# A change to a kernel

A Trainium2 kernel in raw Bass. Each change is traced through the code before it is run; then its result is given, and at the end why.

## The inputs

From the reference program:

~~~python
D_MODEL = 1024
BATCH = 1
SEQ = 1024
DEPTH = 1
CHUNK = 64
HEAD_DIM = 64
PLE_DIM = 256
EPS = 1e-6
A_HEADS = 8
A_KV_HEADS = 2
A_GROUP = A_HEADS // A_KV_HEADS
A_WINDOW = 128
A_BAND_CHUNKS = A_WINDOW // CHUNK
A_WIDTH = A_HEADS * HEAD_DIM
A_QKV = (A_HEADS + 2 * A_KV_HEADS) * HEAD_DIM
B_HEADS = 16
B_HEAD_DIM = 64
B_WIDTH = B_HEADS * B_HEAD_DIM
B_GROUPS = 2
B_STATE = 128
B_CONV = 4
B_XBC = B_WIDTH + 2 * B_GROUPS * B_STATE
B_IN = B_WIDTH + B_XBC + B_HEADS
C_HEADS = 8
C_WIDTH = C_HEADS * HEAD_DIM
C_LEFT_CHUNKS = 8
C_BAND_CHUNKS = C_LEFT_CHUNKS + 1
C_REL_FUTURE = CHUNK - 1
C_REL_PAST = 256
C_REL_SIZE = C_REL_FUTURE + C_REL_PAST + 1
C_QKV = 3 * C_WIDTH
MIX_WIDTH = A_WIDTH + B_WIDTH + C_WIDTH
IN_WIDTH = A_QKV + B_IN + C_QKV
PEER_HEADS = 8
PEER_KEYS = 128
PEER_EXPERTS = PEER_KEYS * PEER_KEYS
PEER_KEY_DIM = 256
PEER_TOPK = 16
PEER_TOKEN_BLOCK = 128
kernel_name = "hybrid_stream_swa_ssd_chunkrel_peer"
~~~

The reference program's inputs, by name, type and shape:

~~~text
x: float32 [1, 1024, 1024]
p: float32 [1, 1, 1024, 256]
mix_norm: float32 [1, 1024]
w_in: float32 [1, 1024, 4880]
a_q_norm: float32 [1, 64]
a_k_norm: float32 [1, 64]
a_sinks: float32 [1, 8]
a_out_norm: float32 [1, 512]
b_conv_w: float32 [1, 4, 1536]
b_conv_b: float32 [1, 1536]
b_dt_bias: float32 [1, 16]
b_a_log: float32 [1, 16]
b_d: float32 [1, 16]
b_out_norm: float32 [1, 1024]
c_q_norm: float32 [1, 64]
c_k_norm: float32 [1, 64]
c_rel_bias: float32 [1, 8, 320]
c_out_norm: float32 [1, 512]
w_out: float32 [1, 2048, 1024]
ffn_norm: float32 [1, 1024]
peer_w_query: float32 [1, 1024, 2048]
peer_sub_keys: float32 [1, 8, 2, 128, 128]
peer_u: float32 [1, 16384, 1024]
peer_v: float32 [1, 16384, 1024]
ple_norm: float32 [1, 1024]
ple_w_gate: float32 [1, 1024, 1024]
ple_w_proj: float32 [1, 256, 1024]
~~~

## The kernel

This version passes the check below. Parts that the changes do not touch are left out, as marked.

~~~python
from contextlib import ExitStack
import numpy as np
import concourse.bass as bass
from concourse import mybir
F32 = mybir.dt.float32
U32 = mybir.dt.uint32
ALU = mybir.AluOpType
ACT = mybir.ActivationFunctionType
AX = mybir.AxisListType
P = 128
SEQ, D = 1024, 1024
TILES = SEQ // P
# ... lines 13 to 16 left out
A_HEADS, A_KV = 8, 2
A_WIDTH, A_QKV = 512, 768
A_PAIRS = A_HEADS // 2
# ... lines 20 to 30 left out
PH, PK, PKD, TOPK = 8, 128, 256, 16
KK = PH * TOPK
GT = 2
GROUPS = TILES // GT
NG = GT * P
RW, UNIT, WCH = 3, 512, 4
RU, RV, Q = 7, 9, 4
STEPS = P // Q
MORE_U, MORE_V = 4, 4
KEPT = 2
GROW_U, GROW_V = 735, 693
# ... lines 42 to 44 left out
SEG_PARTS = 4
# ... lines 46 to 48 left out
LAST = TILES - 1
QUERY_UNITS = 4
LATER = dict(PE=0, ACT=0, DVE=0, SP=0)
PROJECTED = ("aq", "ck", "cq", "cv")
U_AKV, U_P, U_X, U_Z, U_O, U_Q, UNITS = 0, 1, 9, 15, 19, 27, 35
CONSTS = dict(mix_gain=DCH, out_gain=16, ple_gain=DCH, qk_gain=4, sink=A_HEADS, rows=3 * B_HEADS, taps=XCH * B_CONV, conv_bias=XCH,
# ... lines 55 to 62 left out
def blend(*lists):
    at = [((i + 0.5) / len(steps), n, i) for n, steps in enumerate(lists) for i in range(len(steps))]
    return [lists[n][i] for _, n, i in sorted(at)]
def half_of(half):
    return slice(half * 512, (half + 1) * 512)
def tiles_of(g):
    return range(g * GT, g * GT + GT)
def c_items(g, half):
    return [(half * 4 + i, t) for i in range(4) for t in tiles_of(g)]
def c_keys(t):
    return range(max(0, t - C_BAND + 1), t + 1)
def c_units(g, half):
    units = [[]]
    for n, (_, t) in enumerate(c_items(g, half)):
        for k in c_keys(t):
            if len(units[-1]) == 4 or (units[-1] and n - units[-1][0][0] > 1):
                units.append([])
            units[-1].append((n, k))
    return units
def a_steps(g):
    pairs = [(t, p) for t in tiles_of(g) for p in range(A_PAIRS)]
    out = [("a_s", *pairs[0]), ("a_s", *pairs[1]), ("a_t", *pairs[0])]
# ... lines 85 to 90 stand in the diff
        if i + 1 < len(pairs):
            out.append(("a_t", *pairs[i + 1]))
    return out
def project(g, unit):
    return [("p", g, unit, half) for half in range(2)]
def projected_steps(g):
# ... lines 97 to 105 stand in the diff
        items, units = c_items(g, half), c_units(g, half)
        out += [("c_s", g, half, 0), ("c_s", g, half, 1)]
        ahead = 2
        for u, parts in enumerate(units):
            out.append(("c_u", g, half, u))
            for n, k in parts:
                if k == items[n][1] and ahead < len(items):
                    out.append(("c_s", g, half, ahead))
                    ahead += 1
            if u:
                out.append(("c_v", g, half, u - 1))
# ... lines 117 to 127 stand in the diff
def scan_steps(t):
    halves = lambda kind: [(kind, t, c) for c in range(B_GROUPS)]
    sums = [("b_seg", t)] if t < GT else [("b_seg", t, i) for i in range(SEG_PARTS)]
    return sums + halves("b_turn") + [("b_cb", t)] + halves("b_off") + halves("b_diag") + halves("b_state")
def o_order(g):
    if g:
        return [(c, part) for c in range(2) for part in range(4)]
    return [(c, first + i) for first in (0, 2) for c in range(2) for i in range(2)]
def o_steps(g):
    return [("o", g, c, part) for c, part in o_order(g)]
def query_steps(g, units):
    out = []
    for u in units:
        out += project(g, f"q{u}")
# ... lines 142 to 149 stand in the diff
    first, second = (scan_steps(t) for t in tiles_of(g))
    gates = [("z_gate", t) for t in tiles_of(g)]
    turned = [[("y_t", "b", t, half) for half in range(2)] for t in tiles_of(g)]
    mixed = [("y_t", which, t, 0) for which in "ac" for t in tiles_of(g)]
    if g == 0:
        beside = blend([[step] for step in c[2:]], [silu + z[1:2], first[:1] + z[2:3]])
        out += bias + c[:2] + z[:1] + [step for steps in beside for step in steps] + [("y_n", g)] + z[3:] + mixed
        out += first[1:4] + second[:1] + first[4:6] + o[:1] + first[6:] + [("z_silu", g)] + gates[:1]
        out += second[1:4] + [("b_n", 0, 1)] + second[4:6] + o[1:2] + second[6:] + gates[1:] + [("b_n", 1, 1)]
# ... lines 159 to 161 left out
        out += turned[0] + turned[1] + o + [("n2", g * GT, GT)]
    if g == 0:
        return out
    return out + [("n2_t", t, half) for t in tiles_of(g) for half in range(2)] + [("hold", g * GT)]
def first_queries():
    turned, product = ([[(kind, t, half) for half in range(2)] for t in tiles_of(0)] for kind in ("n2_t", "p1"))
    keyed = [[("q_t", t, 0), ("q_s", t, 0)] for t in tiles_of(0)]
    return turned[0] + [("n2", 1, 1)] + product[0] + turned[1] + keyed[0] + product[1] + keyed[1]
def through_hbm(t):
# ... lines 171 to 177 stand in the diff
    t, h, s = n // KK, n // TOPK % PH, n % TOPK
    out = [("slot", n)]
    k = n // TOPK + 2
    if 2 <= k < TILES * PH and 2 <= s <= 12 and s % 2 == 0:
# ... lines 182 to 188 stand in the diff
    if t < LAST and h == 6 and s == 8 and through_hbm(t + 1):
        out.append(("un_in", t + 1))
    if n < SEQ and n % PART == PART - 1:
        out.append(("gelu", n // PART))
    if t < LAST and h == PH - 1 and s == TOPK - 1:
        out.append(("un", t + 1))
    if PART < n <= SEQ + 1 and n % PART == 1:
        out.append(("weigh", n // PART - 1))
    done = n - P - BEHIND
    if done % P == 0 and done >= 0:
        out.append(("add", done // P))
    row = n + 3 - BEHIND
    if 0 <= row < SEQ and row % (EDGE * Q) == 0:
        out.append(("spread", row // (EDGE * Q)))
# ... lines 203 to 219 left out
def beside_slots():
    todo = {}
    def put(n, step):
        todo.setdefault(n, []).append(step)
# ... lines 224 to 226 left out
    for g, (begin, end) in zip(range(1, GROUPS), FRONT_SPANS):
        steps = front_steps(g) + query_steps(g, range(QUERY_UNITS))
        cost = np.cumsum([PACE.get(st[0], 0.2) for st in steps])
        n, first, last = begin, slot_time(begin), slot_time(end)
# ... lines 231 to 235 left out
    for m in range(TILES * PARTS):
# ... lines 237 to 244 left out
def whole_program(later):
    out, todo = before_slots(), beside_slots()
    for n in range(SLOTS):
        out += slot_steps(n) + todo.get(n - later, [])
# ... lines 249 to 256 left out
class Bank:
    def __init__(self, place, before, waits, begin, done):
        self.place, self.n, self.waits, self.begin, self.done = place, before, waits, begin, done
class BankPlan:
    def __init__(self):
        self.filled, self.copied, self.banks, self.used = {}, {}, {}, {}
        self.last, self.held, self.turn = {}, {}, 0
    def take(self, key, pool, width, copies, counted=True, hold=False):
        free = [b for b in pool if b not in self.held.values()]
        places = [(b,) for b in free] if width == 1 else [(b, b + 1) for b in free if b % 2 == 0 and b + 1 in free]
        place = min(places, key=lambda banks: (max(self.used.get(b, -1) for b in banks), banks))
        name = "b" + "".join(str(b) for b in place)
        waits = sorted({self.last[b] for b in place if b in self.last})
        begin = self.copied.get(name, 0)
        self.banks[key] = Bank(name, self.filled.get(name, 0), waits, begin, begin + copies)
        self.filled[name] = self.filled.get(name, 0) + counted
        self.copied[name] = begin + copies
        self.turn += 1
        for b in place:
            self.last[b] = (name, begin + copies)
            self.used[b] = self.turn
            if hold:
                self.held[key, b] = b
    def release(self, key):
        for held in [h for h in self.held if h[0] == key]:
            self.turn += 1
            self.used[self.held.pop(held)] = self.turn
def plan_banks():
    plan = BankPlan()
    copies_of = dict(akv=3, aq=2, ck=2, cq=2, cv=1)
    singles = dict(n1_t=1, a_k=GT, a_turn=1, c_turn=1, a_t=1, c_u=1, x=3, z=1, dt=1, b_turn=2, b_cb=2, b_off=1, b_diag=1,
# ... lines 288 to 293 left out
    for n, step in order:
        kind, *at = step
        vacated = vacated or step == ("n1", 1) or kind == "p1"
# ... lines 297 to 303 left out
        elif kind == "p":
            g, unit, half = at
            for lt in range(GT):
                if half == 0 or unit == "akv":
                    plan.take(("p", g, unit, lt), pool, 1, copies_of.get(unit, 1), hold=True)
# ... lines 309 to 311 left out
        elif kind == "zh":
            g, u, half = at
            for t in tiles_of(g):
                if half == 0:
                    plan.take(("z", t, u), pool, 1, 1, hold=True)
            for t in tiles_of(g):
# ... lines 318 to 327 left out
        elif kind in ("a_s", "c_s"):
            plan.take(step, pool, 2, 2 if kind == "a_s" else 1)
        elif kind == "b_seg" and at[0] >= GT:
            plan.take(step, pool, 1, 1)
        elif kind == "cs":
            plan.take(step, pool, 1, 4 if at[0] else 5)
        elif kind == "a_v" and at[1] == 0:
            plan.take(("a_out", at[0]), pool, 1, 1, counted=False, hold=True)
        elif kind == "a_o":
            plan.release(("a_out", at[0]))
        elif kind == "c_v" and at[2] == 0:
# ... lines 339 to 341 left out
        elif kind in ("g_mm", "g_ple") and at[1] == 0:
            plan.take((kind, at[0]), pool, 2, 1, hold=(kind == "g_ple" and at[0] == LAST))
        elif kind in singles:
            t = at[1] if kind == "y_t" else at[0]
            plan.take(step, pool, 1, 4 if kind in ("n1_t", "y_t", "g_t") and by_scalar(kind, t) else singles[kind])
# ... lines 347 to 353 left out
class Trunk:
    def __init__(self, nc, ctx, io):
# ... lines 356 to 359 left out
        self.bank = plan.banks
        program = whole_program(0)
        self.sq_no = {at: n for n, at in enumerate((g, unit, lt) for g in range(GROUPS) for unit in ("akv", "aq", "ck", "cq") for lt in range(GT))}
        self.pv_no = ordinals(program, "a_v", "c_v")
        self.root_no = ordinals(program, "root")
        self.half_no = {st: n for n, st in enumerate(st for st in program if (st[0] == "p" and st[3] == 0) or st == ("p1", GT - 1, 0) or (st[0] == "o" and st[3] < 3) or (st[0] == "zh" and st[3] == 0))}
        self.ps = ctx.enter_context(nc.psum_tensor("ps", [P, 8, 512], F32))
# ... lines 367 to 394 left out
        self.cs = sb("cs", [P, HB])
# ... lines 396 to 462 left out
        self.rs = sb("rs", [P, TILES])
        self.spread = sb("spread", [P, 32 + 2 * EDGE * Q * 32])
        self.wT = sb("wT", [P, PART])
        self.scores = sb("scores", [P, 2, PH, 2 * PK])
# ... lines 467 to 488 left out
        self.after = dram("after", (SEQ, D))
# ... lines 490 to 496 left out
        for g in range(GROUPS):
            t = g * GT + GT - 1
            ends = ([("p", g, "akv", 1)] + [("p", g, unit, half) for unit in PROJECTED for half in range(2)]
                    + [("x", g, 2 * j + 1) for j in range(6)] + [("zh", g, u, half) if g else ("z", t, u) for u in range(2) for half in range(2)]
                    + o_steps(g) + [("p", g, f"q{u}", half) if g or u else ("p1", GT - 1, half) for u in range(QUERY_UNITS) for half in range(2)])
            for i, step in enumerate(ends):
                self.block_end.setdefault(step, []).append(g * UNITS + i)
        sem = lambda name: ctx.enter_context(nc.semaphore(name))
        used = sorted({b.place for b in self.bank.values()})
        self.filled = {p: sem(f"filled_{p}") for p in used}
# ... lines 507 to 514 left out
        (self.consts_in, self.row_in, self.tile_here, self.tile_held, self.h_out, self.scores_taken, self.consts_made, self.a_dist, self.ext_made,
# ... lines 516 to 519 left out
         self.raw_full, self.conv_full, self.silu_full, self.dt_soft, self.dt_exp, self.dt_done, self.dtA_full, self.tables_full,
# ... lines 521 to 524 left out
         self.stored) = (sem(name) for name in (
# ... lines 526 to 530 left out
            "raw_full conv_full silu_full dt_soft dt_exp dt_done dtA_full tables_full "
# ... lines 532 to 536 left out
    def const_parts(self):
        at, parts = 0, []
        for n in CONSTS.values():
            parts.append(self.consts[:, at:at + n])
            at += n
        return parts
    def u_slot(self, n):
        if n < GROW_U:
            return self.u_ring[:, n % RU, :], self.u_in[n % RU], n // RU * 16 + 16
        turn, slot = divmod(n - GROW_U, RU + MORE_U)
        if slot < MORE_U:
            return self.u_more[slot], self.u_in[RU + slot], turn * 16 + 16
        return self.u_ring[:, slot - MORE_U, :], self.u_in[slot - MORE_U], (GROW_U // RU + turn) * 16 + 16
# ... lines 550 to 566 left out
    def v_slot(self, n):
        if n < GROW_V:
            return self.v_ring[:, n % RV, :], self.v_in[n % RV], n // RV * 16 + 16
        turn, slot = divmod(n - GROW_V, RV + MORE_V)
        if slot < MORE_V:
            return self.v_more[:, slot, :], self.v_in[RV + slot], turn * 16 + 16
        return self.v_ring[:, slot - MORE_V, :], self.v_in[slot - MORE_V], (GROW_V // RV + turn) * 16 + 16
def sync_program(nc, sp, k, io):
# ... lines 575 to 578 left out
    def filled(key):
        b = k.bank[key]
        sp.wait_ge(k.filled[b.place], b.n + 1)
# ... lines 582 to 602 left out
    def begin():
# ... lines 604 to 626 left out
        for lt in range(GT):
# ... lines 628 to 631 left out
    def keep_tiles(g):
        for t in filter(through_hbm, tiles_of(g)):
            sp.wait_ge(k.un_full, t + 1)
            sp.dma_start(rows(k.stream, t), k.h_of(t)).then_inc(k.h_out, 16)
        if g + 1 < GROUPS:
            for lt in range(GT):
                filled(("o", g, 1, lt))
            for t in tiles_of(g + 1):
# ... lines 640 to 652 left out
        for lt in range(GT):
# ... lines 654 to 670 left out
        for half in range(2):
            sp.wait_ge(k.g_done, t + 1 + half)
            sp.dma_start(rows(k.out, t)[:, half_of(half)], k.hg[:, t % 2, half_of(half)]).then_inc(k.stored, 16)
    begin()
    for step in whole_program(LATER["SP"]):
        kind, *at = step
        if step == ("p", 0, "aq", 1):
            keep_bias_rows()
        elif step == ("p", 0, "ck", 1):
# ... lines 680 to 682 left out
        elif kind == "c_bias":
            g, i = at
            copied(("a_s", g * GT + GT - 1, A_PAIRS - 1))
            sp.wait_ge(k.skew_cut, 16 * 2 * C_HEADS)
            load_c_bias(g, i)
        elif kind == "c_s":
# ... lines 689 to 693 left out
        elif step == ("cs", 0):
# ... lines 695 to 714 left out
        for u in k.block_end.get(step, ()):
            if u + RW < GROUPS * UNITS:
                load_block(u + RW)
    sp.wait_ge(k.stored, 16 * (TILES + 1))
# ... lines 719 to 739 left out
        for lt in range(GT):
# ... lines 741 to 752 left out
        row, here, _ = k.u_slot(n)
# ... lines 754 to 765 left out
        row, here, _ = k.v_slot(n)
# ... lines 767 to 774 left out
def scalar_program(nc, act, k):
    chain = Chain(act, k.act_link)
    act_fn = nc.scalar.activation
    def filled(key):
        b = k.bank[key]
        act.wait_ge(k.filled[b.place], b.n + 1)
        return b, k.place[b.place], k.copied[b.place]
# ... lines 782 to 784 left out
    def root(mean, width):
        return act_fn(mean, mean, ACT.Sqrt, bias=k.eps[:, 0:1], scale=1.0 / width)
    def n1(g):
        if g >= 2:
            act.wait_ge(k.tile_held, g - 1)
            act.wait_ge(k.h_out, 16 * (g - 1))
        if g == 0:
            chain.link(act_fn(k.ms[:, 0:1], k.eps[:], ACT.Sqrt, bias=k.eps[:, 0:1], scale=1.0))
        for lt in range(GT):
            act.wait_ge(k.x_here[lt], 16 * (g + 1))
# ... lines 795 to 800 stand in the diff
    def a_bias(g):
        if g == 0:
            act.wait_ge(k.a_dist, 2)
        else:
            b = k.bank["q_s", g * GT - 1, QUERY_UNITS - 1]
            act.wait_ge(k.filled[b.place], b.n + 1)
        act.wait_ge(k.xn_full, GT * (g + 1))
        for i in range(A_HEADS):
            slope = float(np.float32(2.0 ** (-8.0 * (i + 1) / A_HEADS)))
# ... lines 810 to 815 left out
    def project(g, unit, half):
        if half == 0:
            return
        for lt, t in enumerate(tiles_of(g)):
            _, ps, copied_ = filled(("p", g, unit, lt))
            if unit == "akv":
# ... lines 822 to 824 left out
            elif unit == "aq":
# ... lines 826 to 830 left out
            elif unit in ("ck", "cq"):
# ... lines 832 to 839 left out
    def head_roots(g, kind):
        last = k.sq_no[g, "aq" if kind == "a" else kind, GT - 1]
        act.wait_ge(k.sq_sum, last + 1)
        at, n = dict(a=(0, 20), ck=(20, 16), cq=(36, 16))[kind]
        root(k.hm[:, at:at + n], HD).then_inc(k.rooted, 1)
    def gains():
        act.wait_ge(k.qk_ready, 2)
    def a_k(g):
        if g == 0:
            gains()
        _, ps, copied_ = filled(("a_k", g))
        for lt, t in enumerate(tiles_of(g)):
            act_fn(k.kT_a[:, t % 3, :], ps[:, lt * P:(lt + 1) * P], ACT.Copy, scale=k.qk_gain[:, 1:2]).then_inc(copied_, 1)
    def a_turn(t):
        _, ps, copied_ = filled(("a_turn", t))
        lt = t % GT
        act_fn(k.qT_a[:, :, lt * P:(lt + 1) * P], ps.rearrange("p (a n) -> p a n", n=P), ACT.Copy, scale=k.qk_gain[:, 0:1]).then_inc(copied_, 1)
    def c_turn(t, kind):
        _, ps, copied_ = filled(("c_turn", t, kind))
        lt = t % GT
        dst, gain = ((k.kT_c[:, :, t % 6, :], k.qk_gain[:, 3:4]) if kind == "ck" else
                     (k.qT_c[:, :, lt * P:(lt + 1) * P], k.qk_gain[:, 2:3]))
        act_fn(dst, ps.rearrange("p (a n) -> p a n", n=P), ACT.Copy, scale=gain).then_inc(copied_, 1)
    def a_s(t, p):
        o, lt = t * A_PAIRS + p, t % GT
        n = min(t + 1, 2) * P
        copied(("a_s", t, p))
        for side in range(2):
            i = p + 4 * side
            part = k.a_logits[:, o % 2, side, 0:n]
            act_fn(part, part, ACT.Exp, bias=k.a_neg[:, lt, i:i + 1], scale=-1.0, accum_out=k.a_sum[:, lt, i:i + 1]).then_inc(k.a_p_full, 1)
# ... lines 871 to 877 stand in the diff
    def c_s(g, half, n):
        i, t = c_items(g, half)[n]
        o, lt = (g * 2 + half) * 8 + n, t % GT
        copied(("c_s", g, half, n))
        part = k.c_logits[:, o % 2, 0:len(c_keys(t)) * P]
        act_fn(part, part, ACT.Exp, bias=k.c_neg[:, lt, i:i + 1], scale=-1.0, accum_out=k.c_sum[:, lt, i:i + 1]).then_inc(k.c_p_full, 1)
    def x_copy(g, c):
        _, ps, copied_ = filled(("x", g, c))
        o = g * XCH + c
# ... lines 887 to 901 left out
    def dt_soft(g):
# ... lines 903 to 905 left out
        act.wait_ge(k.dt_soft, g + 1)
        chain.link(act_fn(k.soft[:, 1, :], k.soft[:, 1, :], ACT.Exp, scale=-1.0))
        act_fn(k.soft[:, 1, :], k.soft[:, 1, :], ACT.Ln, bias=1.0).then_inc(k.dt_exp, 1)
    def cs(g):
        b, ps, copied_ = filled(("cs", g))
        n = GT * B_HEADS
        act_fn(k.cs[:], ps[:, 0:n], ACT.Copy).then_inc(copied_, 1)
# ... lines 913 to 919 left out
        _, ps, copied_ = filled(("z", t, u))
        act_fn(k.z_of(t // GT)[:, t % GT, u * UNIT:(u + 1) * UNIT], ps, ACT.Copy).then_inc(copied_, 1)
    def y_n(g):
# ... lines 923 to 929 left out
        root(k.ms[:, 2:6], 512).then_inc(k.yn_root, 1)
# ... lines 931 to 933 left out
    def b_seg_part(t, i):
        g, lt = divmod(t, GT)
        b, ps, copied_ = filled(("b_seg", t, i))
        if i == 0 and lt == 0:
            act.wait_ge(k.pv_done, k.pv_no["c_v", g, 1, len(c_units(g, 1)) - 1] + 1)
# ... lines 939 to 941 left out
        for j in range(heads):
            hd = i * heads + j
            at = lt * B_HEADS + hd
            last = act_fn(k.seg[:, hd, :], ps[:, j * P:(j + 1) * P], ACT.Relu, bias=k.cs[:, at:at + 1], scale=-1.0)
# ... lines 946 to 949 left out
    def b_seg(t):
        act.wait_ge(k.seg1_in if t else k.seg0_in, 16)
        lt, seg = t % GT, k.seg_of(t)
        for hd in range(B_HEADS):
            at = lt * B_HEADS + hd
            last = act_fn(seg[:, hd, :], seg[:, hd, :], ACT.Relu, bias=k.cs[:, at:at + 1], scale=-1.0)
# ... lines 956 to 960 left out
            cols = slice(j * HD, (j + 1) * HD)
            last = act_fn(dst[:, cols], ps[:, cols], ACT.Copy, scale=table[:, at + j:at + j + 1])
        return last
    def b_turn(t, c):
        b, ps, copied_ = filled(("b_turn", t, c))
        copied(("y_t", "b", t - GT, 1))
        act.wait_ge(copied_, b.begin + 1)
        scale_heads(k.y_b[:, t % GT, c * B_HALF:(c + 1) * B_HALF], ps, k.rows[:, 2, :], c * 8).then_inc(copied_, 1)
    def b_off(t, c):
# ... lines 970 to 976 stand in the diff
            for u in range(2):
                copied(("z", t, u))
        act_fn(k.z_of(g), k.z_of(g), ACT.Silu).then_inc(k.z_full, 1)
    def b_n(t, n):
        act.wait_ge(k.gated, t + n)
        if t >= GT:
            act.wait_ge(k.bn_full, t)
        at = 6 + t % GT
        for i in range(n):
            lt = t % GT + i
            chain.link(act_fn(k.z_of(t // GT)[:, lt, :], k.y_b[:, lt, :], ACT.Square, accum_out=k.ms[:, at + i:at + i + 1]))
        root(k.ms[:, at:at + n], B_WIDTH).then_inc(k.bn_root, 1)
# ... lines 989 to 992 left out
    def n2(t, n):
        g = t // GT
        for lt in range(t % GT, t % GT + n):
# ... lines 996 to 998 left out
        root(k.rs[:, t:t + n], D).then_inc(k.n2_root, 1)
# ... lines 1000 to 1004 left out
        _, ps, copied_ = filled(("n2_t", t, half))
        lt = t % GT
        act_fn(k.uT[:, 4 * half:4 * half + 4, lt * P:(lt + 1) * P], ps.rearrange("p (c n) -> p c n", n=P), ACT.Copy).then_inc(copied_, 1)
    def q_t(t, u):
        _, ps, copied_ = filled(("q_t", t, u))
        act_fn(k.qT[:, t % GT, :], ps, ACT.Copy).then_inc(copied_, 1)
    def q_s(t, u):
        _, ps, copied_ = filled(("q_s", t, u))
        if t >= 2:
            act.wait_ge(k.scores_taken, (t - 2) * PH + 2 * u + 2)
# ... lines 1015 to 1025 left out
        _, ps, copied_ = filled(("w_turn", m))
        act_fn(k.wT[:], ps[:, 0:PART], ACT.Copy).then_inc(copied_, 1)
    def rows_of_values(m):
        _, ps, copied_ = filled(("rows", m))
# ... lines 1030 to 1034 left out
        _, ps, copied_ = filled(key)
        for c in range(4):
            act_fn(dst[:, c, :], ps[:, c * P:(c + 1) * P], ACT.Copy, scale=gains[:, c:c + 1]).then_inc(copied_, 1)
    def n1_t(t, half):
        four = slice(4 * half, 4 * half + 4)
        copy_scaled(("n1_t", t, half), k.uT[:, four, t % GT * P:(t % GT + 1) * P], k.mix_gain[:, four])
    def y_t(which, t, half):
        at = dict(a=0, b=4 + 4 * half, c=12)[which]
# ... lines 1043 to 1057 left out
    def g_root(t):
# ... lines 1059 to 1062 left out
        else:
            act.wait_ge(k.sum_full, TILES + 1)
# ... lines 1065 to 1067 left out
        root(k.g_ms[:, 0:1], D).then_inc(k.g_root, 1)
    def g_p(t):
        _, ps, copied_ = filled(("g_p", t))
        act_fn(k.p_T, ps[:, 0:PLE].rearrange("p (c n) -> p c n", n=P), ACT.Copy).then_inc(copied_, 1)
    def g_sig(t):
        b, ps, copied_ = filled(("g_mm", t))
        act.wait_ge(k.g_rs, t + 1)
        if t:
            act.wait_ge(k.g_done, t)
        if t < LAST:
            act_fn(k.gate, ps, ACT.Sigmoid, scale=k.g_ms[:, 0:1]).then_inc(copied_, 1)
            return
        for half in range(2):
            act.wait_ge(k.filled[b.place], b.n + 1 + half)
            act_fn(k.gate[:, half_of(half)], ps[:, half_of(half)], ACT.Sigmoid, scale=k.g_ms[:, 0:1]).then_inc(copied_, 1)
    act.wait_ge(k.consts_made, 6)
    for step in whole_program(LATER["ACT"]):
# ... lines 1085 to 1090 stand in the diff
        elif kind == "p":
            project(*at)
        elif kind == "root":
            head_roots(*at)
        elif kind == "a_k":
            a_k(*at)
        elif kind == "a_turn":
            a_turn(*at)
        elif kind == "c_turn":
            c_turn(*at)
        elif kind == "a_s":
# ... lines 1102 to 1109 stand in the diff
            copy_turned(step, k.pv_no["c_v", at[0], at[1], at[2]], len(c_units(at[0], at[1])[at[2]]))
        elif kind == "x":
            x_copy(*at)
        elif kind == "x_silu":
            x_silu(*at)
        elif kind == "dt_soft":
            dt_soft(*at)
        elif kind == "cs":
            cs(*at)
        elif kind == "z":
            z(*at)
        elif kind == "zh":
            g, u, half = at
            if half:
                for t in tiles_of(g):
# ... lines 1125 to 1133 left out
        elif kind == "b_cb":
            b_cb(*at)
# ... lines 1136 to 1153 left out
        elif kind == "n1_t" and by_scalar("n1_t", at[0]):
            n1_t(*at)
# ... lines 1156 to 1171 left out
def vector_program(nc, dve, k):
# ... lines 1173 to 1178 left out
    def filled(key):
        b = k.bank[key]
        dve.wait_ge(k.filled[b.place], b.n + 1)
        return b, k.place[b.place], k.copied[b.place]
# ... lines 1183 to 1210 left out
    def n1_t(t, half):
        if t == 0 and half == 0:
            dve.wait_ge(k.consts_in, 16)
        _, ps, copied_ = filled(("n1_t", t, half))
        lt = t % GT
        tt(k.uT[:, 4 * half:4 * half + 4, lt * P:(lt + 1) * P], ps.rearrange("p (c n) -> p c n", n=P),
           k.mix_gain[:, 4 * half:4 * half + 4].unsqueeze(2).broadcast_to([P, 4, P]), ALU.mult).then_inc(copied_, 1)
    def square_sums(g, unit):
        for lt in range(GT):
            b = k.bank["p", g, unit, lt]
            at, n = dict(akv=(lt * 10 + 8, 2), aq=(lt * 10, 8), ck=(20 + lt * 8, 8), cq=(36 + lt * 8, 8))[unit]
            dve.wait_ge(k.copied[b.place], b.begin + 1)
            o = k.sq_no[g, unit, lt]
            nc.vector.tensor_reduce(k.hm[:, at:at + n], heads(k.sq[:, o % 2, 0:n * HD]), axis=AX.X, op=ALU.add).then_inc(k.sq_sum, 1)
    def head_roots(g, kind):
        dve.wait_ge(k.rooted, k.root_no["root", g, kind] + 1)
        at, n = dict(a=(0, 20), ck=(20, 16), cq=(36, 16))[kind]
        chain.link(nc.vector.reciprocal(k.hm[:, at:at + n], k.hm[:, at:at + n]))
        for lt in range(GT):
            if kind == "a":
                for unit in ("akv", "aq"):
# ... lines 1232 to 1241 left out
    def a_s(t, p):
        _, ps, copied_ = filled(("a_s", t, p))
        o, (g, lt) = t * A_PAIRS + p, divmod(t, GT)
        if o == 0:
            dve.wait_ge(k.ext_out, 32)
            dve.wait_ge(k.sink_turned, 1)
        if lt == 0 and p == 0:
            dve.wait_ge(k.a_bias_full, A_HEADS * (g + 1))
        n = min(t + 1, 2) * P
        for side in range(2):
            i = p + 4 * side
# ... lines 1253 to 1263 stand in the diff
        chain.link(tt(total, total, k.a_sink[:, lt, :], ALU.add))
        chain.link(nc.vector.reciprocal(total, total))
        dve.wait_ge(k.pv_done, k.pv_no["a_v", t, A_PAIRS - 1] + 1)
        b = k.bank["a_out", t]
        tt(heads(k.y_a[:, lt, :]), heads(k.place[b.place]), spread_heads(total, A_HEADS), ALU.mult).then_inc(k.copied[b.place], 1)
    def far_bias(g, i):
        copied(("a_s", g * GT + GT - 1, A_PAIRS - 1))
        far = k.c_bias[:, i, 0:C_FAR]
        chain.link(nc.vector.memset(far, 0.0))
        nc.vector.memset(far[CHUNK:P, 0:CHUNK], -NEG).then_inc(k.far_made, 1)
    def c_s(g, half, no):
        _, ps, copied_ = filled(("c_s", g, half, no))
# ... lines 1276 to 1278 left out
        o, lt, n = (g * 2 + half) * 8 + no, t % GT, len(c_keys(t)) * P
# ... lines 1280 to 1283 left out
    def c_o(g, half):
# ... lines 1285 to 1287 left out
        dve.wait_ge(k.pv_done, k.pv_no["c_v", g, half, len(c_units(g, half)) - 1] + 1)
        b = k.bank["c_out", g, half]
        for lt in range(GT):
# ... lines 1291 to 1299 left out
            if j < B_CONV - 2:
                chain.link(ins)
        ins.then_inc(k.conv_full, 1)
    def dt(g):
        _, ps, copied_ = filled(("dt", g))
        if g == 0:
            dve.wait_ge(k.consts_in, 16)
        tt(by_tile(k.soft[:, 0, :]), by_tile(ps[:, 0:GT * B_HEADS]), row_of(0), ALU.add).then_inc(copied_, 1)
    def dt_soft(g):
# ... lines 1309 to 1314 stand in the diff
        if g == 0:
            dve.wait_ge(k.rows_ready, 1)
        if g >= 2:
            filled(("b_seg", g * GT - 1, SEG_PARTS - 1))
        stt(by_tile(k.dtA[:]), by_tile(k.dt[:]), -1.0, row_of(1), ALU.mult, ALU.mult).then_inc(k.dtA_full, 1)
    def cs(g):
        b, ps, copied_ = filled(("cs", g))
        n = GT * B_HEADS
        dve.wait_ge(copied_, b.begin + (3 if g else 4))
        tt(k.to_end[:], ps[:, 2 * P:2 * P + n], k.cs[:], ALU.subtract).then_inc(copied_, 1)
    def of_heads(table, t, c):
        at = t % GT * B_HEADS + c * 8
        return spread_heads(table[:, at:at + 8], 8)
    def b_turn(t, c):
        _, ps, copied_ = filled(("b_turn", t, c))
        cols = slice(c * B_HALF, (c + 1) * B_HALF)
        tt(heads(k.xdt[:, cols]), heads(ps), of_heads(k.dt, t, c), ALU.mult).then_inc(copied_, 1)
# ... lines 1332 to 1339 stand in the diff
        b, ps, copied_ = filled(("b_off", t, c))
        if c == 0:
            dve.wait_ge(k.tables_full, g + 1)
        cols = slice(c * B_HALF, (c + 1) * B_HALF)
        if t < GT:
            tt(heads(k.xend[:, cols]), heads(ps), of_heads(k.from_start, t, c), ALU.mult).then_inc(copied_, 1)
        tt(heads(k.state[:, cols]), heads(k.state[:, cols]), of_heads(k.whole, t, c), ALU.mult).then_inc(k.state_full, 1)
        if c == 0:
            dve.wait_ge(k.seg_exp, t + 1)
            copied(("b_cb", t))
# ... lines 1350 to 1358 left out
        _, ps, copied_ = filled(("b_diag", t, c))
# ... lines 1360 to 1362 left out
        _, ps, copied_ = filled(("b_state", t, c))
# ... lines 1364 to 1372 left out
    def y_t(which, t, half):
        _, ps, copied_ = filled(("y_t", which, t, half))
        lt = t % GT
        at = dict(a=0, b=4 + 4 * half, c=12)[which]
# ... lines 1377 to 1379 left out
        _, ps, copied_ = filled(("o", g, c, lt))
# ... lines 1381 to 1391 left out
        for lt in range(t % GT, t % GT + n):
# ... lines 1393 to 1395 left out
        for lt in range(t % GT, t % GT + n):
# ... lines 1397 to 1403 left out
    def top(kk, step):
        if step < 2:
            t, head = divmod(kk, PH)
# ... lines 1407 to 1435 left out
        else:
            par, at = kk // PH % 2, kk % PH * TOPK
            if kk >= 2 * PH:
                b = k.bank["rows", (kk - 2 * PH) // 2]
                dve.wait_ge(k.filled[b.place], b.n + 1)
                _, here, count = k.u_slot((kk - 2 * PH + 1) * TOPK - 1)
# ... lines 1442 to 1445 left out
    def g_norm(kk):
        dve.wait_ge(k.gexp_full, kk + 1)
        chain.link(nc.vector.reciprocal(k.gsum[:], k.gsum[:]))
        at = kk % PH * TOPK
        ts(k.gates[:, kk // PH % 2, at:at + TOPK], k.gexp[:], k.gsum[:, 0:1], None, ALU.mult).then_inc(k.gates_full, 1)
# ... lines 1451 to 1490 left out
        for half in range(2):
# ... lines 1492 to 1494 left out
        _, ps, copied_ = filled(("g_t", t, half))
        tt(k.fT[:, half * 4:half * 4 + 4, :], ps.rearrange("p (c n) -> p c n", n=P),
           k.ple_gain[:, half * 4:half * 4 + 4].unsqueeze(2).broadcast_to([P, 4, P]), ALU.mult).then_inc(copied_, 1)
    def g_out(t):
        b, ps, copied_ = filled(("g_ple", t))
        if t == LAST:
            mixed = k.bank["g_mm", t]
            for half in range(2):
                cols = half_of(half)
                dve.wait_ge(k.copied[mixed.place], mixed.begin + 1 + half)
                tt(k.gate[:, cols], ps[:, cols], k.gate[:, cols], ALU.mult).then_inc(copied_, 1)
                dve.wait_ge(copied_, b.begin + 1 + half)
                tt(k.hg[:, t % 2, cols], k.hg[:, t % 2, cols], k.gate[:, cols], ALU.add).then_inc(k.g_done, 1)
            return
        copied(("g_mm", t))
        tt(k.gate, ps, k.gate, ALU.mult).then_inc(copied_, 1)
        dve.wait_ge(copied_, b.done)
# ... lines 1512 to 1518 stand in the diff
                make_a_bias()
        elif kind == "n1_t" and not by_scalar("n1_t", at[0]):
            n1_t(*at)
        elif kind == "p_sum":
            square_sums(*at)
            if step == ("p_sum", 0, "akv"):
# ... lines 1525 to 1534 stand in the diff
            far_bias(*at)
        elif kind == "c_s":
            c_s(*at)
        elif kind == "c_o":
# ... lines 1539 to 1548 stand in the diff
            inverse(k.yn_root, at[0] + 1, k.ms[:, 2:6], k.yn_rs)
        elif kind == "b_turn":
            b_turn(*at)
        elif kind == "b_cb":
            b_cb(*at)
        elif kind == "b_off":
            b_off(*at)
        elif kind == "b_diag":
            b_diag(*at)
# ... lines 1558 to 1588 left out
def tensor_program(nc, pe, k):
    mm, turn = nc.tensor.matmul, nc.tensor.transpose
# ... lines 1591 to 1609 left out
    def n1_t(t, half):
        pe.wait_ge(k.xn_full, t + 1)
        ps, filled = open_(("n1_t", t, half))
        for c in range(4):
            at = (4 * half + c) * P
            last = turn(ps[:, c * P:(c + 1) * P], k.xn[:, t % GT, at:at + P], ident)
        last.then_inc(filled, 1)
    def project(g, unit, half):
        if unit == "akv":
            for t in tiles_of(g):
                for part in range(2):
                    copied(("n1_t", t, part))
            w = block(g, U_AKV)
            for lt, t in enumerate(tiles_of(g)):
# ... lines 1624 to 1628 left out
        if unit == "q0" and half == 0:
            for t in tiles_of(g):
# ... lines 1631 to 1636 left out
        for lt, t in enumerate(tiles_of(g)):
# ... lines 1638 to 1658 left out
    def a_k(g):
        pe.wait_ge(k.hn_full, hn_count(g, "a"))
        ps, filled = open_(("a_k", g))
        for lt in range(GT):
            last = turn(ps[:, lt * P:(lt + 1) * P], k.kn_a[:, lt, :], ident)
        last.then_inc(filled, 1)
    def hn_count(g, kind):
        return g * 4 * GT + dict(a=2 * GT, ck=3 * GT, cq=4 * GT)[kind]
    def a_turn(t):
        ps, filled = open_(("a_turn", t))
        for a in range(A_PAIRS):
            last = turn(ps[:, a * P:(a + 1) * P], k.qn_a[:, t % GT, a].rearrange("p s d -> p (s d)"), ident)
        last.then_inc(filled, 1)
    def c_turn(t, kind):
        pe.wait_ge(k.hn_full, hn_count(t // GT, kind))
        ps, filled = open_(("c_turn", t, kind))
        cn = k.cn[:, "kq".index(kind[1]), t % GT, :]
        for a in range(4):
            last = turn(ps[:, a * P:(a + 1) * P], cn[:, a * P:(a + 1) * P], ident)
# ... lines 1678 to 1680 left out
    def a_s(t, p):
        copied(("a_turn", t))
        copied(("a_k", t // GT))
        ps, filled = open_(("a_s", t, p))
# ... lines 1685 to 1690 left out
    def a_t(t, p):
        o = t * A_PAIRS + p
        pe.wait_ge(k.a_p_full, 2 * (o + 1))
        ps, filled = open_(("a_t", t, p))
        n = len(a_keys(t))
        for side in range(2):
            for j in range(n):
                at = (side * n + j) * P
                last = turn(ps[:, at:at + P], k.a_logits[:, o % 2, side, j * P:(j + 1) * P], ident)
        last.then_inc(filled, 1)
    def a_v(t, p):
        copied(("a_t", t, p))
        ps, _ = open_(("a_out", t)) if p == 0 else again(("a_out", t))
        no, n = k.pv_no["a_v", t, p], len(a_keys(t))
# ... lines 1705 to 1710 left out
    def y_t(which, t, half):
# ... lines 1712 to 1718 left out
        ps, filled = open_(("y_t", which, t, half))
        for c in range(4):
            last = turn(ps[:, c * P:(c + 1) * P], src[:, c * P:(c + 1) * P], ident)
        last.then_inc(filled, 1)
    def c_s(g, half, no):
        i, t = c_items(g, half)[no]
        copied(("c_turn", t, "cq"))
        copied(("c_turn", t, "ck"))
        ps, filled = open_(("c_s", g, half, no))
# ... lines 1728 to 1731 left out
    def c_u(g, half, u):
# ... lines 1733 to 1735 left out
        ps, filled = open_(("c_u", g, half, u))
        for j, (n, kt) in enumerate(parts):
            at = (kt - c_keys(items[n][1])[0]) * P
            last = turn(ps[:, j * P:(j + 1) * P], k.c_logits[:, (first + n) % 2, at:at + P], ident)
        last.then_inc(filled, 1)
    def c_v(g, half, u):
        parts, items = c_units(g, half)[u], c_items(g, half)
        copied(("c_u", g, half, u))
# ... lines 1744 to 1746 left out
        ps, _ = again(("c_out", g, half)) if u else open_(("c_out", g, half))
        no = k.pv_no["c_v", g, half, u]
# ... lines 1749 to 1756 left out
        ps, filled = open_(("x", g, c))
# ... lines 1758 to 1763 left out
        ps, filled = open_(("dt", g))
        for lt in range(GT):
# ... lines 1766 to 1769 left out
    def cs(g):
        pe.wait_ge(k.dtA_full, g + 1)
        ps, filled = open_(("cs", g))
# ... lines 1773 to 1778 left out
        ps, filled = open_(("b_seg", t, i))
# ... lines 1780 to 1784 left out
    def b_turn(t, c):
        pe.wait_ge(k.silu_full, t // GT + 1)
        ps, filled = open_(("b_turn", t, c))
        for j in range(4):
            last = turn(ps[:, j * P:(j + 1) * P], k.xbc[:, 4 * c + j, cols(t)], ident)
        last.then_inc(filled, 1)
    def b_cb(t):
        ps, filled = open_(("b_cb", t))
        for c in range(B_GROUPS):
            turn(ps[:, c * P:(c + 1) * P], k.xbc[:, 8 + c, cols(t)], ident)
# ... lines 1795 to 1804 left out
        ps, filled = open_(("b_off", t, c))
# ... lines 1806 to 1808 left out
        ps, filled = open_(("b_diag", t, c))
# ... lines 1810 to 1813 left out
    def b_state(t, c):
        pe.wait_ge(k.xend_full, t * B_GROUPS + c + 1)
        copied(("b_cb", t))
        ps, filled = open_(("b_state", t, c))
# ... lines 1818 to 1820 left out
        ps, filled = open_(("z", t, u))
# ... lines 1822 to 1824 left out
    def z_half(g, u, half):
        w = block(g, U_Z + 2 * u + half)
        for t in tiles_of(g):
# ... lines 1828 to 1834 left out
    def o(g, c, part):
        w = block(g, U_O + o_order(g).index((c, part)))
        if c == 0:
            for t in tiles_of(g):
                copied(("y_t", *(("a", t, 0), ("c", t, 0), ("b", t, 0), ("b", t, 1))[part]))
        for lt, t in enumerate(tiles_of(g)):
# ... lines 1841 to 1847 left out
    def n2_t(t, half):
        pe.wait_ge(k.un_full, t + 1)
        ps, filled = open_(("n2_t", t, half))
        for c in range(4):
            at = (4 * half + c) * P
            last = turn(ps[:, c * P:(c + 1) * P], k.un[:, t % GT, at:at + P], ident)
        last.then_inc(filled, 1)
    def q_t(t, u):
        copied(("p", t // GT, f"q{u}", t % GT))
        ps, filled = open_(("q_t", t, u))
        for j in range(4):
            last = turn(ps[:, j * P:(j + 1) * P], k.q[:, t % GT, j * P:(j + 1) * P], ident)
# ... lines 1860 to 1863 left out
        ps, filled = open_(("q_s", t, u))
# ... lines 1865 to 1874 left out
        ps, filled = open_(("rows", m))
# ... lines 1876 to 1878 left out
        ps, filled = open_(("w_turn", m))
# ... lines 1880 to 1892 left out
        for half in range(2):
# ... lines 1894 to 1899 left out
    def g_p(t):
        pe.wait_ge(k.p_in, t * 16 + 16)
        ps, filled = open_(("g_p", t))
        for c in range(PLE // P):
            last = turn(ps[:, c * P:(c + 1) * P], k.p_tok[:, c * P:(c + 1) * P], ident)
        last.then_inc(filled, 1)
    def g_t(t, half):
# ... lines 1907 to 1910 left out
        else:
            pe.wait_ge(k.sum_full, TILES + half)
        ps, filled = open_(("g_t", t, half))
        for c in range(4):
            at = (half * 4 + c) * P
            last = turn(ps[:, c * P:(c + 1) * P], k.sum_of(t)[:, at:at + P], ident)
# ... lines 1917 to 1922 left out
        ps, filled = again(("g_mm", t))
# ... lines 1924 to 1934 left out
        ps, filled = again(("g_ple", t))
# ... lines 1936 to 1941 left out
    for step in whole_program(LATER["PE"]):
        kind, *at = step
        if kind == "n1_t":
            n1_t(*at)
# ... lines 1946 to 1949 left out
        elif kind == "a_k":
            a_k(*at)
        elif kind == "a_turn":
            a_turn(*at)
        elif kind == "c_turn":
            c_turn(*at)
        elif kind == "a_s":
            a_s(*at)
        elif kind == "a_t":
            a_t(*at)
        elif kind == "a_v":
            a_v(*at)
        elif kind == "y_t":
            y_t(*at)
        elif kind == "c_s":
            c_s(*at)
        elif kind == "c_u":
            c_u(*at)
        elif kind == "c_v":
            c_v(*at)
# ... lines 1970 to 1973 left out
        elif kind == "cs":
            cs(*at)
# ... lines 1976 to 1979 left out
        elif kind == "b_cb":
            b_cb(*at)
# ... lines 1982 to 2042 left out
    for at in [0, c0 + C_WIDTH, c0, c0 + 2 * C_WIDTH]:
# ... lines 2044 to 2052 left out
def constants(of, dt_weights):
# ... lines 2054 to 2058 left out
    parts += [twice(of(name)) for name in ("a_q_norm", "a_k_norm", "c_q_norm", "c_k_norm")] + [repeated(of("a_sinks"))]
    parts += [repeated(of(name)) for name in ("b_dt_bias", "b_a_log", "b_d")] + [taps, by_channel(of("b_conv_b")), dt_weights]
    return np.ascontiguousarray(np.concatenate(parts, axis=1))
def kernel(**inputs):
# ... lines 2063 to 2069 left out
    arrays["keys_turned"] = np.ascontiguousarray(of("peer_sub_keys").reshape(2 * PH, PK, P).transpose(2, 0, 1).reshape(P, -1))
# ... lines 2071 to 2075 left out
~~~

## The check

Each version is built for the chip and then run in the instruction-level simulator with its race detector on. The run must end, and the outputs must be finite and agree with the reference within bounds. A version can fail by a data race, a semaphore race, a deadlock, NaN or inf, wrong values, a read of memory that it has not written, or a refusal by the build. The simulator fills memory that was never written with NaN and refuses most reads of bytes that still belong to an earlier tile. The race detector takes semaphore waits and drains, with what follows from them, as order. Queue order serves between TensorE's matmuls and transposes, except in the row-tile case below; on another engine it does not order a compute instruction's write after an earlier compute instruction's read, whatever the distance. It also counts as data races, when nothing orders them, two engines on one PSUM bank and 32-partition quadrant, reads included; two matmuls from different row tiles of one tiling mode into one bank and quadrant; and two Pool instructions in which different Q7 cores both read or both write the same 16 partitions, the cores being counted from each operand's start partition. A wait on an engine's compute instruction covers its earlier compute instructions. Most reads of SBUF or PSUM bytes last written under another tensor's name are refused, padding included.

## Change 1, to the kernel above

~~~diff
--- before.py
+++ after.py
@@ -85,6 +85,8 @@
     for i, (t, p) in enumerate(pairs):
         if i + 2 < len(pairs):
             out.append(("a_s", *pairs[i + 2]))
+        if p == A_PAIRS - 1:
+            out.append(("a_e", t))
         out.append(("a_v", t, p))
         if p == A_PAIRS - 1:
             out.append(("a_o", t))
@@ -97,9 +99,14 @@
     turn = lambda kind: [("c_turn", t, kind) for t in tiles_of(g)]
     (aq0, aq1), (ck0, ck1), (cq0, cq1), (cv0, cv1) = (project(g, unit) for unit in PROJECTED)
     sums = lambda unit: ("p_sum", g, unit)
-    return ([("p", g, "akv", 1), aq0, sums("akv"), aq1, ck0, sums("aq"), ("root", g, "a"), ck1] + [("a_k", g)]
-            + [("a_turn", t) for t in tiles_of(g)] + [sums("ck"), ("root", g, "ck"), cq0, cq1] + turn("ck")
-            + [cv0, sums("cq"), ("root", g, "cq"), cv1] + turn("cq"))
+    norm = lambda kind: ("hnorm", g, kind)
+    if g:
+        return ([("p", g, "akv", 1), aq0, sums("akv"), aq1, ck0, sums("aq"), ("root", g, "a"), ck1, norm("a"), sums("ck"), ("root", g, "ck"), cq0]
+                + [("a_k", g)] + [("a_turn", t) for t in tiles_of(g)] + [norm("ck"), cq1] + turn("ck")
+                + [cv0, sums("cq"), ("root", g, "cq"), cv1, norm("cq")])
+    return ([("p", g, "akv", 1), aq0, sums("akv"), aq1, ck0, sums("aq"), ("root", g, "a"), norm("a"), ck1] + [("a_k", g)]
+            + [("a_turn", t) for t in tiles_of(g)] + [sums("ck"), ("root", g, "ck"), norm("ck"), cq0, cq1] + turn("ck")
+            + [cv0, sums("cq"), ("root", g, "cq"), norm("cq"), cv1] + turn("cq"))
 def c_steps(g):
     out = []
     for half in range(2):
@@ -117,11 +124,11 @@
         out += [("c_v", g, half, len(units) - 1), ("c_o", g, half)]
     return out
 def x_steps(g):
-    out = [("dt", g), ("dt_soft", g)]
+    between = {0: [("dt_soft", g)], 1: [("dt_end", g)], 3: [("cs", g)]} if g else {1: [("cs", g)]}
+    out = [("dt", g)] if g else [("dt", g), ("dt_soft", g), ("dt_end", g)]
     for c in range(XCH):
         out.append(("x", g, c))
-        if c == 1:
-            out.append(("cs", g))
+        out += between.get(c, [])
         if c:
             out.append(("x_conv", g, c - 1))
     return out + [("x_conv", g, XCH - 1)]
@@ -142,8 +149,11 @@
         out += [(st, t, u) for st in ("q_t", "q_s") for t in tiles_of(g)]
     return out
 def front_steps(g):
-    out = [("n1", g)] + [("n1_t", t, half) for t in tiles_of(g) for half in range(2)]
-    out += projected_steps(g) + blend(a_steps(g), x_steps(g))
+    out = [("n1", g), ("n1_r", g)] + [("n1_t", t, half) for t in tiles_of(g) for half in range(2)]
+    a = a_steps(g)
+    if g:
+        a = a[:3] + [("c_turn", t, "cq") for t in tiles_of(g)] + a[3:]
+    out += projected_steps(g) + blend(a, x_steps(g))
     silu, bias = [("x_silu", g)], [("c_bias", g, 0), ("c_bias", g, 1)]
     c, o = c_steps(g), o_steps(g)
     z = [("zh", g, u, half) for u in range(2) for half in range(2)] if g else [("z", t, u) for u in range(2) for t in tiles_of(g)]
@@ -171,7 +181,7 @@
     return t >= GT and t % GT > 0
 def norm_no(t):
     return t if t < GT else GT - 1 + t // GT
-PACE = dict(n1=9.0, n1_t=1.2, p=4.7, a_k=0.7, a_turn=1.2, c_turn=1.2, a_s=0.9, a_t=1.2, a_v=0.9, c_s=1.2, c_u=1.2, c_v=0.9, x=3.7,
+PACE = dict(n1=5.0, n1_r=4.5, n1_t=1.2, p=4.7, a_k=0.7, a_turn=1.2, c_turn=1.2, a_s=0.9, a_t=1.2, a_v=0.9, c_s=1.2, c_u=1.2, c_v=0.9, x=3.7,
             dt=1.8, cs=0.4, z=4.7, zh=4.7, y_n=9.0, b_seg=1.4, b_turn=1.2, b_cb=1.0, b_off=4.0, b_diag=3.5, b_state=0.6, y_t=1.2, b_n=12.0, o=4.7, n2=10.0,
             n2_t=1.2, q_t=1.2, q_s=1.2)
 def slot_steps(n):
@@ -182,7 +192,7 @@
         out.append(("top", k, s // 2 - 1))
     if 2 <= k - 1 < TILES * PH and s == 1:
         out.append(("g_exp", k - 1))
-    if 2 <= k - 1 < TILES * PH and s == 3:
+    if 2 <= k - 1 < TILES * PH and s == 6:
         out.append(("g_norm", k - 1))
     if n == 1:
         out.append(("g_norm", 1))
@@ -795,6 +805,7 @@
             mean = k.ms[:, lt:lt + 1]
             chain.link(act_fn(k.xn[:, lt, :], k.x_in[:, lt, :], ACT.Square, accum_out=mean))
             root(mean, D).then_inc(k.n1_root, 1)
+    def n1_scale(g):
         for lt in range(GT):
             act.wait_ge(k.n1_rs, GT * g + lt + 1)
             act_fn(k.xn[:, lt, :], k.x_in[:, lt, :], ACT.Copy, scale=k.ms[:, lt:lt + 1]).then_inc(k.xn_full, 1)
@@ -871,7 +882,7 @@
     def copy_turned(key, no, n):
         _, ps, copied_ = filled(key)
         act_fn((k.pT_a if key[0] == "a_t" else k.pT_c)[:, no % 2, 0:n, :], ps[:, 0:n * P].rearrange("p (k n) -> p k n", n=P), ACT.Copy).then_inc(copied_, 1)
-    def a_o(t):
+    def a_sinks(t):
         act.wait_ge(k.se_full, t + 1)
         part = k.a_sink[:, t % GT, :]
         act_fn(part, part, ACT.Exp, scale=-1.0).then_inc(k.se_exp, 1)
@@ -970,7 +981,8 @@
         _, ps, copied_ = filled(("b_off", t, c))
         scale_heads(k.xend[:, c * B_HALF:(c + 1) * B_HALF], ps, k.from_start, t % GT * B_HEADS + c * 8).then_inc(copied_, 1)
     def b_cb(t):
-        _, ps, copied_ = filled(("b_cb", t))
+        b, ps, copied_ = filled(("b_cb", t))
+        act.wait_ge(copied_, b.begin + 1)
         act_fn(k.bnat, ps[:, 0:2 * P], ACT.Copy).then_inc(copied_, 1)
     def z_silu(g):
         for t in tiles_of(g):
@@ -1085,6 +1097,8 @@
         kind, *at = step
         if kind == "n1":
             n1(*at)
+        elif kind == "n1_r":
+            n1_scale(*at)
             a_bias(*at)
         elif kind == "p1":
             first_query(*at)
@@ -1102,8 +1116,8 @@
             a_s(*at)
         elif kind == "a_t":
             copy_turned(step, k.pv_no["a_v", at[0], at[1]], 2 * min(at[0] + 1, 2))
-        elif kind == "a_o":
-            a_o(*at)
+        elif kind == "a_e":
+            a_sinks(*at)
         elif kind == "c_s":
             c_s(*at)
         elif kind == "c_u":
@@ -1253,11 +1267,13 @@
             nc.vector.tensor_tensor_reduce(
                 out=k.a_logits[:, o % 2, side, 0:n], in0=ps[:, side * 512:side * 512 + n], in1=k.a_bias[:, i, 2 * P - n:],
                 scale=1.0, scalar=k.sink[:, i:i + 1], op0=ALU.add, op1=ALU.min, accum_out=k.a_neg[:, lt, i:i + 1]).then_inc(copied_, 1)
-    def a_o(t):
+    def a_sinks(t):
         lt = t % GT
         for p in range(A_PAIRS):
             copied(("a_s", t, p))
         tt(k.a_sink[:, lt, :], k.sink[:], k.a_neg[:, lt, :], ALU.subtract).then_inc(k.se_full, 1)
+    def a_o(t):
+        lt = t % GT
         dve.wait_ge(k.se_exp, t + 1)
         dve.wait_ge(k.a_p_full, (t + 1) * A_HEADS)
         total = k.a_sum[:, lt, :]
@@ -1309,6 +1325,7 @@
         copied(("dt", g))
         chain.link(ts(k.soft[:, 2, :], k.soft[:, 0, :], 0.0, None, ALU.max))
         stt(k.soft[:, 1, :], k.soft[:, 2, :], 2.0, k.soft[:, 0, :], ALU.mult, ALU.subtract).then_inc(k.dt_soft, 1)
+    def dt_end(g):
         dve.wait_ge(k.dt_exp, g + 1)
         tt(k.dt[:], k.soft[:, 1, :], k.soft[:, 2, :], ALU.add).then_inc(k.dt_done, 1)
         dve.wait_ge(k.dt_done, g + 1)
@@ -1332,8 +1349,7 @@
         if t < GT:
             tt(heads(k.y_b[:, t % GT, cols]), heads(ps), spread_heads(k.rows[:, 2, c * 8:c * 8 + 8], 8), ALU.mult).then_inc(copied_, 1)
     def b_cb(t):
-        b, ps, copied_ = filled(("b_cb", t))
-        dve.wait_ge(copied_, b.begin + 1)
+        _, ps, copied_ = filled(("b_cb", t))
         tt(heads(k.cbm, P), heads(ps[:, 2 * P:4 * P], P), k.tri[:].unsqueeze(1).broadcast_to([P, B_GROUPS, P]), ALU.mult).then_inc(copied_, 1)
     def b_off(t, c):
         g, o = t // GT, t * B_GROUPS + c
@@ -1512,7 +1528,7 @@
         tt(k.sum_of(t), k.sum_of(t), k.gate, ALU.add).then_inc(k.g_done, 1)
     for step in whole_program(LATER["DVE"]):
         kind, *at = step
-        if kind == "n1":
+        if kind == "n1_r":
             for lt, t in enumerate(tiles_of(at[0])):
                 inverse(k.n1_root, t + 1, k.ms[:, lt:lt + 1], k.n1_rs)
             if at[0] == 0:
@@ -1525,10 +1541,12 @@
                 make_c_bias()
             elif step == ("p_sum", 0, "aq"):
                 scale_gains()
-        elif kind == "root":
+        elif kind == "hnorm":
             head_roots(*at)
         elif kind == "a_s":
             a_s(*at)
+        elif kind == "a_e":
+            a_sinks(*at)
         elif kind == "a_o":
             a_o(*at)
         elif kind == "c_bias":
@@ -1539,10 +1557,11 @@
             c_o(*at)
         elif kind == "x_conv":
             x_conv(*at)
-        elif kind == "dt":
+        elif kind == "dt_soft":
             dt(*at)
-        elif kind == "dt_soft":
             dt_soft(*at)
+        elif kind == "dt_end":
+            dt_end(*at)
         elif kind == "cs":
             cs(*at)
         elif kind == "y_n":
~~~

### Trace

1. The diff, hunk by hunk.
 - a_steps: adds `("a_e", t)` before the last `a_v` of each tile.
 - projected_steps: adds `hnorm`. For g>0 it moves `sums("ck")`, `root ck` and `cq0` ahead of `a_k`, and drops the cq turns.
 - x_steps: splits off `dt_end`. For g>0, `dt_soft`, `dt_end` and `cs` follow x 0, 1 and 3.
 - front_steps: adds `n1_r`. For g>0 the cq `c_turn` goes after the first three a steps.
 - PACE: costs for `n1` and `n1_r`.
 - slot_steps: `g_norm` moves from s=3 to s=6 (gexp, gsum, gates).
 - ACT: `n1_scale` split off (ms, xn, x_in); `a_sinks` on `a_e` (a_sink, se_full, se_exp); `b_cb` waits for the first copy.
 - DVE: `a_sinks`/`a_o` split; `dt_end` split (soft, dt, dtA); `b_cb` loses its wait; dispatch of `n1_r`, `hnorm`, `a_e`, `dt_soft`, `dt_end`.

2. n1. ACT at `n1` squares both tiles into xn and ms and raises `n1_root` twice. At `n1_r` it waits `k.n1_rs >= GT*g+lt+1`, and DVE raises that at its own `n1_r` through `inverse(k.n1_root, t + 1, ...)`. For g=1, lt=0, ACT waits for 3 and DVE waits `n1_root >= 3`. ACT's two roots of g=1 came at step n1, so neither side waits on something later. Does anything write ms columns 0 and 1 between the two steps when slots fall in between? The printed users take 2:6 (`y_n`) and 6 up (`b_n`), and the gate code uses `g_ms`. `a_bias` still follows the scaling and waits `xn_full >= GT*(g+1)`, which that scaling supplies. PE's `n1_t` waits `xn_full >= t+1`. This closes.

3. hnorm, numbering. ACT `root` raises `rooted`, and DVE waits `k.root_no["root", g, kind] + 1`. That table still numbers the `root` steps in the order a, ck, cq, and every `hnorm` follows its root. `hn_full` is counted a, ck, cq: `hn_count(1,"a")` = 8+4 = 12, ck 14, cq 16. The new order keeps norm a, norm ck, norm cq. PE's `a_k` (12) follows norm a, `c_turn` ck (14) follows norm ck, and `c_turn` cq (16) follows norm cq.

4. Is `sq[:, o % 2]` overwritten before it is summed? ACT fills it at the half-1 steps. The g=1 order is akv1, aq0, sums akv, aq1, ck0, sums aq, root a, ck1, norm a, sums ck, root ck, cq0, ..., cq1, ..., sums cq. Each sum precedes the next fill in program order, and `sq_no` enumerates akv, aq, ck, cq in that same order. The roots use hm 0:20, 20:36 and 36:52, which are disjoint. So sums ck does not touch the columns that norm a reads.

5. Norm ck comes later. From ck1 to norm ck, PE now opens cq (2), a_k (1) and a_turn (2), where formerly it opened a_k and a_turn. With the two of ck that makes seven openings. The lines that set pools and releases are left out. Could a bank wait close a cycle? If an `a_turn` had to take a ck bank, PE would wait for ACT's copies at ck1. ACT makes them after PE's fill at ck1 and sums aq, all before cq0. Among the front steps, DVE has no work on cq0, a_k or a_turn. PE's stall would therefore end, unless an interleaved slot step of DVE needs PE, and those bodies are not all printed. The planner also takes the least recently used bank, so no printed line forces such a wait. For cq, the banks opened after cq1 and before the norm are two c_turn and two cv, as many as before the change.

6. Moved cq turns. `a[:3]` is a_s, a_s, a_t, and then come c_turn cq for both tiles. PE's `c_s` waits `copied(("c_turn", t, "cq"))`, and all c steps come after the blend. ACT writes `qT_c` only after PE's fill of that turn. PE's earlier `c_s` readers of the former group precede that fill, and a wait on an instruction covers the earlier ones. Closed.

7. a_e. In group 0 the trip i=3 (t=0, p=3) gives a_s(1,1), a_e 0, a_v(0,3), a_o 0. DVE `a_sinks` waits for all four a_s copies of the tile, which its own queue issued at earlier steps. It writes `a_sink[:, lt, :]` and raises se_full to t+1. ACT at the same step waits for that and raises se_exp, and DVE `a_o` waits `se_exp >= t+1`. The last trip, i=7, has no further a_s and the same order.
 Does the a_sink write for t=2 race with the `a_o(0)` read on the same engine? DVE queue order would not suffice. The wait on the copies of a_s(2,p), issued on DVE after `a_o(0)`, covers that earlier instruction. The next write of a_neg is covered as well: `a_o` waits on se_exp, which follows se_full of the a_neg reader. `a_v` does not touch a_sink.

8. dt. DVE runs `dt` and `dt_soft` at the `dt_soft` step. The bank filled at `dt` is released by `copied_` there, after x 0 for g>0. ACT's `dt_soft` waits the DVE semaphore at the same step and raises dt_exp. DVE waits for that at `dt_end`, which is after `dt_soft` in both lists. PE's `cs` waits `dtA_full >= g+1`, raised in `dt_end`: for g=0 that precedes every x, and for g=1 it comes after x 1 while cs comes after x 3. soft[:,2] is written in `dt_soft` and read in `dt_end`; ACT touches only soft[:,1] in the printed lines. Before DVE reads soft[:,2], the wait on dt_exp covers its producer: ACT raised it after waiting on `k.dt_soft`, set by DVE's later instruction. Closed.

9. b_cb. The copies count is still 2. DVE now copies first, after `filled`, and ACT waits `b.begin + 1`. Could ACT's own increment meet that wait? It comes after the wait, so only DVE's can. The two engines read one bank in sequence, and the Trainium skill's PSUM page counts even read against read on one bank and quadrant as a collision, so the wait is needed and is present.
 What did the removed DVE wait also order? It ordered ACT's earlier work before DVE's cbm write. cbm readers of t-1 come before `b_diag(t-1)`; PE runs that before `b_cb(t)`, and DVE waits for that fill. The mask lines themselves are left out. `b_off` at c=0 still has `copied(("b_cb", t))`, which needs both copies, and PE's `b_state` waits for both before it reads bnat. ACT needs DVE's `b_cb`, whose printed wait is only PE's fill, so no cycle appears.

10. g_norm. At slot n=16 (k=3) g_exp(2) sits at s=1 and g_norm(2) now at s=6, after top(3,1) at s=4 and top(3,2) at s=6. Does g_exp(3) overwrite gexp too early? It comes at s=1 of the next block, after g_norm(2). The gates of head 2 are first used by `weigh(1)` at slot 65, so slot 22 is in time.
 The earlier wait on `gexp_full` also stood before top steps 1 and 2. If those wrote the input of g_exp, its read would lose that order. The middle of `top` is left out, so nothing printed shows such a write. Step 0 already preceded the wait, and the later steps (s=8, 10, 12) still follow it.

11. Names and dispatch. `a_sinks`, `n1_scale` and `dt_end` are defined where they are called, and `dt` is still reached from `dt_soft`. The new step kinds have no PSUM take in the printed `plan_banks`, and PE needs no branch for them. No operand, shape or buffer is new, so legality and space do not move.

12. Weighing. No fault follows from the printed lines. The riskiest changed access is the reversed pair on the b_cb bank, closed by `act.wait_ge(copied_, b.begin + 1)`, with `b_off` and `b_state` still waiting for both copies. What remains is the unseen middle of `top`, which could hold a race, and the unseen pool sizes of step 5, which could hold a hang. The forecast is a pass.

Verdict before the run: it passes the check (chance of passing: 80 in 100).

### Result

The version passed the check. It also gave the right result on a Trainium2 chip.

## Why change 1 passed

A near version failed with a data race:

~~~text
PsumBankConflict: PSUM bank conflict (core 0): Activation READ(ps) and the earlier DVE READ(ps) both use PSUM bank 6, partitions 0-31, and nothing orders them: the earlier instruction is DVE instruction #171 and engine Activation is only synchronized with DVE instructions through #162.
Prior Instruction I-12306 : DVE TensorTensor wait:S[filled_b6]>=5 out=[dt.float32@front_set+25856:[[26118, 128], [1, 256]]] in=[dt.float32@ps_set+3328:[[4096, 128], [1, 256]], dt.float32@tri_set:[[128, 128], [0, 2], [1, 128]]] op=AluOpType.mult  update:S[copied_b6]++1
[cut]
~~~

From that version to this one:

~~~diff
--- before.py
+++ after.py
@@ -982,5 +982,6 @@
         scale_heads(k.xend[:, c * B_HALF:(c + 1) * B_HALF], ps, k.from_start, t % GT * B_HEADS + c * 8).then_inc(copied_, 1)
     def b_cb(t):
-        _, ps, copied_ = filled(("b_cb", t))
+        b, ps, copied_ = filled(("b_cb", t))
+        act.wait_ge(copied_, b.begin + 1)
         act_fn(k.bnat, ps[:, 0:2 * P], ACT.Copy).then_inc(copied_, 1)
     def z_silu(g):
~~~

The easiest place to break was the `b_cb` bank, because the change reverses who reads it first. ACT copies `ps[:, 0:2 * P]` into `k.bnat`; DVE multiplies `ps[:, 2 * P:4 * P]` into `k.cbm`. The columns differ, but bank and partitions are the same, and both engines become free at the same fill. DVE loses its wait for the first copy, so ACT must gain one: `act.wait_ge(copied_, b.begin + 1)`. ACT's own increment follows that wait, so DVE's has to satisfy it.

The near version lacks only that line and the name `b`, and it fails exactly there. The message names an ACT read of `ps` against DVE `TensorTensor`, with `tri_set` as an operand and `S[copied_b6]++1` as its update. Its input starts at `ps_set+3328`, which is 6 × 512 + 256: column `2 * P` of bank 6. ACT was ordered with DVE only through #162, while the read was #171. The added wait orders ACT after that increment.

The deciding rule comes from the message, and the PSUM page agrees: two engines on one bank and quadrant collide, reads included. `b_off` keeps `copied(("b_cb", t))` and `b_state` keeps its own, so users still wait for both copies.

The trace in hindsight. Step 9 decided it: it found the reversed pair, the need for a wait although both sides read, and the line that supplies it. The near version's message confirms that need.

The recounts hold: hn_count 12, 14 and 16, seven openings in step 5, and g_norm(2) at slot 22.

Step 5 rested on left-out pools and releases, and step 10 on the left-out middle of `top`; step 9 also leaves the mask lines unseen. The simulator pass settles these doubts for the checked run: no hang and no race was reported. The correct result on a chip is a separate observation.

To carry over. When a change reverses which of two engines reads a shared PSUM bank first, check that the wait moves to the engine that now comes second, even if both only read and their columns are disjoint.
